# A change to a kernel

A Trainium2 kernel in Tile. Each change is traced through the code before it is run; then its result is given, and at the end why.

## The inputs

From the reference program:

~~~python
D_MODEL = 1024
BATCH = 1
SEQ = 1024
DEPTH = 1
SSM_WIDTH = D_MODEL // 2
SSM_GROUP = 16
SSM_GROUPS = SSM_WIDTH // SSM_GROUP
SSM_STATE = 64
DT_MIN = 0.001
DT_MAX = 0.1
HEAD_DIM = 64
HEADS_PER_GROUP = 4
ATTN_PATTERNS = ((128, 1), (512, 4), (2048, 16))
N_HEADS = HEADS_PER_GROUP * len(ATTN_PATTERNS)
ATTN_WIDTH = N_HEADS * HEAD_DIM
ATTN_OUT_WIDTH = HEADS_PER_GROUP * HEAD_DIM
ROPE_THETA = 10000.0
N_BRANCHES = 2
IN_WIDTH = SSM_WIDTH + 3 * ATTN_WIDTH + N_BRANCHES * D_MODEL
D_FF = -(-8 * D_MODEL // (3 * 256)) * 256
CONV_WIDTH = 3
LN_EPS = 1e-5
NEG_INF = -1e30
DEEPNORM_ALPHA = (2 * DEPTH) ** 0.25
DEEPNORM_BETA = (8 * DEPTH) ** -0.25
kernel_name = "hybrid_s5_dilated_attn_convffn_deepnorm"
~~~

The reference program's inputs, by name, type and shape:

~~~text
x: float32 [1, 1024, 1024]
positions: int32 [1, 1024]
w_in: float32 [1, 1024, 4864]
b_in: float32 [1, 4864]
ssm_lam_re: float32 [1, 2, 32, 64]
ssm_lam_im: float32 [1, 2, 32, 64]
ssm_log_dt: float32 [1, 2, 32]
ssm_b_re: float32 [1, 2, 32, 64, 16]
ssm_b_im: float32 [1, 2, 32, 64, 16]
ssm_c_re: float32 [1, 2, 32, 16, 64]
ssm_c_im: float32 [1, 2, 32, 16, 64]
ssm_d: float32 [1, 512]
w_glu_v: float32 [1, 512, 1024]
w_glu_g: float32 [1, 512, 1024]
w_attn_br: float32 [1, 256, 1024]
w_out: float32 [1, 1024, 1024]
ln1_g: float32 [1, 1024]
ln1_b: float32 [1, 1024]
w_up: float32 [1, 1024, 5632]
conv_w: float32 [1, 3, 5632]
conv_b: float32 [1, 5632]
w_down: float32 [1, 2816, 1024]
ln2_g: float32 [1, 1024]
ln2_b: float32 [1, 1024]
~~~

## The kernel

This version passes the check below. Parts that the changes do not touch are left out, as marked.

~~~python
import math
from contextlib import ExitStack
import numpy as np
import concourse.bass as bass
from concourse import mybir
F32 = mybir.dt.float32
F32R = mybir.dt.float32r
I32 = mybir.dt.int32
AF = mybir.ActivationFunctionType
ALU = mybir.AluOpType
PSUM = bass.MemoryType.PSUM
DRAM = bass.MemoryType.DRAM
P = 128
S = 1024
D = 1024
KT = 8
NG = 32
NST = 64
NCH = 16
SSMW = 512
HD = 64
NFF = 22
ALPHA = 2.0 ** 0.25
EPS = 1e-5
RMAGIC = 12582912.0
NEG = -1e30
TCK = {"schedule_with_timeline_sim": True}
DILS = (1, 4, 16)
LAG = 3
GATES0 = 8
KEEP = 5
def _parts(value, bits, n):
    out, rest = [], value
    for _ in range(n - 1):
        e = math.floor(math.log2(abs(rest))) - bits + 1
        p = math.floor(rest / 2.0 ** e) * 2.0 ** e
        out.append(p)
        rest -= p
    out.append(float(np.float32(rest)))
    return out
PI_PARTS = _parts(math.pi, 8, 4)
TWO_PI_PARTS = [2.0 * p for p in PI_PARTS]
INV_PI = float(np.float32(1.0 / math.pi))
INV_2PI = float(np.float32(0.5 / math.pi))
TWO_PI_DN = float(np.nextafter(np.float32(2.0 * math.pi), np.float32(0)))
if TWO_PI_DN * 0.5 > math.pi:
    TWO_PI_DN = float(np.nextafter(np.float32(TWO_PI_DN), np.float32(0)))
PI_DN = float(np.nextafter(np.float32(math.pi), np.float32(0)))
_OUTS = [((S, D), "float32")]
# ... lines 50 to 67 left out
def prepare(inp):
# ... lines 69 to 77 left out
    def ftiles(m):
        n = m.shape[1] // P
        return c(m.reshape(-1, P, n, P).transpose(2, 1, 0, 3).reshape(n, P, -1))
    o["wq"] = ftiles(w[:, 512:1280])
    o["wk"] = ftiles(w[:, 1280:2048])
# ... lines 83 to 89 left out
    o["lam"] = c(np.tile(np.concatenate(lam, axis=1), (2, 1)))
# ... lines 91 to 107 left out
class K:
    def __init__(self, tc, A, out, dbg=None):
        self.tc, self.nc, self.A, self.out, self.dbg = tc, tc.nc, A, out, dbg or {}
        self.pinned = False
    def pool(self, name, bufs, space=bass.MemoryType.SB, side=None):
        return self.tc.tile_pool(name=name, bufs=bufs, space=space, side=side, reuse_waits="tile")
    def tt(self, out, a, b, op, eng=None):
        (eng or self.nc.vector).tensor_tensor(out, a, b, op)
    def ts(self, out, a, s1, op0, s2=None, op1=None, eng=None):
        e = eng or self.nc.vector
        if op1 is None:
            e.tensor_scalar(out, a, s1, None, op0)
        else:
            e.tensor_scalar(out, a, s1, s2, op0, op1)
    def stt(self, out, a, s, b, op0, op1):
        self.nc.vector.scalar_tensor_tensor(out, a, s, b, op0, op1)
    def act(self, out, a, f, **kw):
        self.nc.scalar.activation(out, a, f, **kw)
    def split(self, raw, hi, lo, lo_eng):
        self.act(hi, raw, AF.Copy)
        lo_eng.tensor_tensor(lo, raw, hi.bitcast(F32), ALU.subtract)
    def load_w(self, src, eng=None, keep=None):
        nc, r = self.nc, self.ring
        raw = r.tile([P, 1024], F32, tag="raw", name="raw")
        nc.sync.dma_start(raw, src)
        if keep:
            self.n_kept = getattr(self, "n_kept", 0) + 1
        hi, lo = ((keep.tile([P, 1024], F32R, name=f"w{t}{self.n_kept}") if keep else r.tile([P, 1024], F32R, tag=t, name=f"w{t}"))
                  for t in ("hi", "lo"))
        self.split(raw, hi, lo, eng or nc.gpsimd)
        return hi, lo
    def mm(self, *args, **kw):
        self.pin(self.nc.tensor.matmul(*args, **kw))
    def transpose(self, out, a):
        self.pin(self.nc.tensor.transpose(out, a, self.ident))
    def pin(self, ins):
        if self.pinned:
            self.tc.keep_in_program_order(ins)
    def mm3_steps(self, ps, terms):
        n = len(terms)
        for i, (ah, al, bh, bl) in enumerate(terms):
            self.mm(ps, ah, bh, start=(i == 0), stop=False)
            yield
            self.mm(ps, ah, bl, start=False, stop=False)
            yield
            self.mm(ps, al, bh, start=False, stop=(i == n - 1))
            yield
    def mm3(self, ps, terms):
        for _ in self.mm3_steps(ps, terms):
            pass
    def rint(self, out, a):
        self.ts(out, a, RMAGIC, ALU.add, RMAGIC, ALU.subtract)
    def run(self, upto="all"):
        tc, nc, A = self.tc, self.nc, self.A
        with ExitStack() as ctx:
            cst = ctx.enter_context(self.pool("cst", 1))
            self.ring = ctx.enter_context(self.pool("ring", 3))
            dram = ctx.enter_context(tc.tile_pool(name="dram", bufs=1, space=DRAM))
            self.gd = [dram.tile([P, S], F32, name=f"gd{i}") for i in range(16)]
            self.qkd = [dram.tile([192, S], F32, name=f"qkd{i}") for i in range(12)]
            self.csd = [dram.tile([P, 256], F32, name=f"csd{i}") for i in range(3)]
            self.vd = [dram.tile([S, 256], F32, name=f"vd{i}") for i in range(3)]
            self.zd = [dram.tile([P, 1024], F32, name=f"zd{i}") for i in range(4)]
            self.hd = [dram.tile([P, D], F32, name=f"hd{i}") for i in range(8)]
            self.kd = [dram.tile([P, 240], F32, name=f"kd{i}") for i in range(8)]
            self.atd = [dram.tile([S, 264], F32, name=f"atd{i}") for i in range(2)]
            cbig = cst.tile([P, 320 + 3 * P], F32, name="cbig")
            self.csm = csm = cst.tile([P, 8], F32, name="csm")
# ... lines 176 to 183 left out
            with ExitStack() as cx:
# ... lines 185 to 188 left out
                for k in range(KT):
                    self.xh.append(xp.tile([P, S], F32R, name=f"xh{k}"))
                    self.xl.append(xp.tile([P, S], F32R, name=f"xl{k}"))
# ... lines 192 to 195 left out
                        self.feature_tile(A["wk"][2 * gi + pr], self.bq[:, 6 + 2 * gi + pr:7 + 2 * gi + pr], self.qkd[6 + 2 * gi + pr])
# ... lines 197 to 202 left out
                def gates():
                    for i in range(GATES0, 16):
                        yield from self.feature_steps(A["wg"][i], self.bg[:, i:i + 1], self.gd[i], i == 15)
                self.attention_phase(atp, gates(), (16 - GATES0) * 48)
            mp = right.enter_context(self.pool("mp", 1, side="right"))
            self.mh = mp.tile([P, KT, S], F32R, name="mh")
            self.ml = mp.tile([P, KT, S], F32R, name="ml")
# ... lines 210 to 212 left out
    def feature_tile(self, *args):
        for _ in self.feature_steps(*args):
            pass
    def feature_steps(self, src, bias, dst, last=False):
        nc = self.nc
        wh, wl = self.load_w(src)
        wh, wl = (t.rearrange("p (k f) -> p k f", k=KT) for t in (wh, wl))
        cols = [slice(512 * h, 512 * h + 512) for h in range(2)]
        pss = [self.psg.tile([P, 512], F32, tag="a", name="psg") for _ in range(2)]
        steps = [self.mm3_steps(pss[h], [(wh[:, k], wl[:, k], self.xh[k][:, cols[h]], self.xl[k][:, cols[h]]) for k in range(KT)])
                 for h in range(2)]
        if last:
            for _ in range(KT):
                for st in steps:
                    for _ in range(3):
                        next(st)
                        yield
        for h in range(2):
            c, ps = cols[h], pss[h]
            yield from steps[h]
            o = self.gsb.tile([P, 512], F32, tag="g", name="gout")
# ... lines 234 to 241 left out
    def v_tiles(self, gi):
        nc = self.nc
        wv = [self.load_w(self.A["wv"][gi, q]) for q in range(2)]
        wv = [[t.rearrange("p (k f) -> p k f", k=4) for t in w] for w in wv]
        for i in range(0, 8, 2):
            o = self.gsb.tile([P, 2, 256], F32, tag="g", name="vout")
            ps = self.psg.tile([P, 2, 256], F32, tag="a", name="psv")
            for e in range(2):
                c = slice(P * (i + e), P * (i + e) + P)
                self.mm3(ps[:, e], [(self.xh[k][:, c], self.xl[k][:, c], wv[k // 4][0][:, k % 4], wv[k // 4][1][:, k % 4])
                                    for k in range(KT)])
            self.tt(o, ps, self.bv[:, 256 * gi:256 * gi + 256].unsqueeze(1).to_broadcast([P, 2, 256]), ALU.add)
            nc.sync.dma_start(self.vd[gi][P * i:P * i + 2 * P, :].rearrange("(e p) f -> p e f", e=2), o)
    def ssm_phase(self, cs, bp):
        tc, nc, A = self.tc, self.nc, self.A
        co = cs.enter_context(self.pool("co", 1))
        self.utm = co.tile([P, NG, 8, NCH], F32, name="utm")
        wts = {}
        with self.pool("xraw", 1) as xr:
            raws = []
            for q in range(2):
                rw = xr.tile([P, 1024], F32, name=f"rawu{q}")
                raws.append(rw)
                for a in range(4):
                    kt = 4 * q + a
                    c = slice(256 * a, 256 * a + 256)
                    nc.sync.dma_start(rw[:, c], A["wu"][0, q][:, c])
                    rx = xr.tile([P, S], F32, name=f"rawx{kt}")
                    raws.append(rx)
                    if kt == 0:
                        for h in range(2):
                            cc = slice(512 * h, 512 * h + 512)
                            nc.sync.dma_start(rx[:, cc], A["xT"][kt][:, cc])
                    else:
                        nc.sync.dma_start(rx, A["xT"][kt])
            bud = co.tile([P, 2, SSMW], F32, name="bud")
            lam = co.tile([P, 2, 64], F32, name="lam")
            ldt = co.tile([P, 64], F32, name="ldt")
# ... lines 280 to 282 left out
            for q in range(2):
                hi = self.ring.tile([P, 1024], F32R, tag="hi", name="uhi")
                lo = self.ring.tile([P, 1024], F32R, tag="lo", name="ulo")
                wts[0, q] = hi, lo
                for a in range(4):
                    kt = 4 * q + a
                    c = slice(256 * a, 256 * a + 256)
                    nc.vector.tensor_copy(hi[:, c], raws[5 * q][:, c])
                    self.tt(lo[:, c], raws[5 * q][:, c], hi[:, c].bitcast(F32), ALU.subtract)
                    for h in range(2 if kt == 0 else 1):
                        cc = slice(512 * h, 512 * h + 512) if kt == 0 else slice(0, S)
                        self.split(raws[5 * q + 1 + a][:, cc], self.xh[kt][:, cc], self.xl[kt][:, cc], nc.vector)
        nc.sync.dma_start(self.cbig, A["cbig"])
# ... lines 296 to 298 left out
        bqg = bp.tile([P, 28], F32, name="bqg")
        self.bq, self.bg = bqg[:, 0:12], bqg[:, 12:28]
        self.bv = bp.tile([P, 768], F32, name="bvt")
# ... lines 302 to 304 left out
        with self.pool("psu", 4, space=PSUM) as psu:
            def evac(s2, half, ps):
                c = slice(256 * half, 256 * half + 256)
                for j in range(2):
                    self.tt(self.utm[:, 16 * half:16 * half + 16, 2 * s2 + j], ps[:, j].rearrange("p (g c) -> p g c", c=NCH),
                            bub[:, c].rearrange("p (g c) -> p g c", c=NCH), ALU.add)
            def lhs(t, kt, s):
                return t[kt][:, 7 - s::8]
            ps = [psu.tile([P, 2, 256], F32, tag="u", name=f"psu{i}") for i in range(4)]
            for kt in range(8):
                wh, wl = (t.rearrange("p (a n) -> p a n", a=4)[:, kt % 4] for t in wts[0, kt // 4])
                for s in range(8):
                    o = ps[s // 2][:, s % 2]
                    a, b = lhs(self.xh, kt, s), lhs(self.xl, kt, s)
                    st = kt == 0 and s % 2 == 0
                    nc.tensor.matmul(o, a, wh, start=st, stop=False, skip_group_check=True)
                    nc.tensor.matmul(o, a, wl, start=False, stop=False, skip_group_check=True)
# ... lines 322 to 324 left out
            for q in range(2):
                wts[1, q] = self.load_w(A["wu"][1, q])
            for s2 in range(4):
                pt = psu.tile([P, 2, 256], F32, tag="u", name="psu_b")
                for j in range(2):
                    terms = []
                    for kt in range(8):
                        wh, wl = (t.rearrange("p (a n) -> p a n", a=4)[:, kt % 4] for t in wts[1, kt // 4])
                        s = 2 * s2 + j
                        terms.append((lhs(self.xh, kt, s), lhs(self.xl, kt, s), wh, wl))
# ... lines 335 to 341 left out
        for cb in range(4):
            z = self.late.tile([P, 8, P], F32, tag="z", name="z", bufs=1)
# ... lines 344 to 347 left out
            for h in range(2):
                zt = self.late.tile([P, 4, P], F32, tag="zt", name="zt", bufs=1)
                pt = pst.tile([P, 4, P], F32, tag="t", name="psz")
# ... lines 351 to 354 left out
    def coefficients(self, co, lre, lim, ldt):
        ts, tt, stt = self.ts, self.tt, self.stt
        nc = self.nc
        n_ = [0]
        def t(shape=(P, 64), dt=F32):
            n_[0] += 1
            return self.tmp.tile(list(shape), dt, tag=f"c{n_[0]}", name=f"c{n_[0]}")
        self.tmpx = self.pool("ctmp", 1, side="right")
        self.tmp = self.tmpx.__enter__()
        def exp_parts(x0, lo, hi, need_e, need_m1):
# ... lines 365 to 367 left out
            self.rint(n, n)
            stt(r, n, -0.693359375, x, ALU.mult, ALU.add)
            stt(r, n, 2.12194440e-4, r, ALU.mult, ALU.add)
            ts(p, r, 1.0 / 362880.0, ALU.mult)
            for k in (40320.0, 5040.0, 720.0, 120.0, 24.0, 6.0):
                stt(p, p, 1.0 / k, r, ALU.add, ALU.mult)
            stt(p, p, 0.5, r, ALU.add, ALU.mult)
            tt(em, p, r, ALU.mult)
            tt(em, em, r, ALU.add)
# ... lines 377 to 381 left out
            for src, dst in ((n1, s1), (n, s2)):
                ts(dst, src, 127.0, ALU.add, 8388608.0, ALU.mult)
                nc.vector.tensor_copy(ii, dst)
                nc.vector.tensor_copy(dst, ii.bitcast(F32))
            e = m1 = None
            if need_e:
                e = t()
                stt(e, em, 1.0, s1, ALU.add, ALU.mult)
                tt(e, e, s2, ALU.mult)
            if need_m1:
# ... lines 392 to 406 left out
        self.rho = co.tile([P, 64], F32, name="rho")
        nc.vector.tensor_copy(self.rho, e8)
        n, r, r2, e, d = t(), t(), t(), t(), t()
        ts(n, y, INV_PI, ALU.mult)
        self.rint(n, n)
        stt(r, n, -PI_PARTS[0], y, ALU.mult, ALU.add)
        stt(r, n, -PI_PARTS[1], r, ALU.mult, ALU.add)
        rl = t()
        nc.vector.memset(rl, 0.0)
# ... lines 416 to 430 left out
        for k in (13, 11, 9, 7, 5, 3):
            sg = 1.0 if (k // 2) % 2 == 0 else -1.0
            stt(sn, sn, sg / f(k), r2, ALU.add, ALU.mult)
        stt(sn, sn, 1.0, r, ALU.add, ALU.mult)
        ts(cn, r2, 1.0 / f(16), ALU.mult)
        for k in (14, 12, 10, 8, 6, 4, 2):
            sg = 1.0 if (k // 2) % 2 == 0 else -1.0
            stt(cn, cn, sg / f(k), r2, ALU.add, ALU.mult)
        ts(cn, cn, 1.0, ALU.add)
        s2, cx, am1, ar, ai = t(), t(), t(), t(), t()
        stt(s2, sn, 2.0, sn, ALU.mult, ALU.mult)
        ts(cx, s2, -1.0, ALU.mult, 1.0, ALU.add)
        tt(am1, em1, cx, ALU.mult)
        tt(am1, am1, s2, ALU.subtract)
        ts(ar, am1, 1.0, ALU.add)
        stt(ai, sn, 2.0, cn, ALU.mult, ALU.mult)
        tt(ai, ai, ex, ALU.mult)
        den, kr, ki, q = t(), t(), t(), t()
# ... lines 449 to 460 left out
        self.fh = fh = co.tile([P, 64], F32, name="fh")
        self.fl = fl = co.tile([P, 64], F32, name="fl")
        ts(fh, r, INV_PI, ALU.mult)
        ts(fh, fh, 192.0, ALU.add, 192.0, ALU.subtract)
        for part in PI_PARTS:
            stt(r, fh, -part, r, ALU.mult, ALU.add)
        tt(r, r, rl, ALU.add)
        ts(fl, r, INV_PI, ALU.mult)
        for z in (fh, fl):
            ts(z[:, 32:64], z[:, 32:64], -1.0, ALU.mult)
        self.pk = [co.tile([P, 8, 64], F32, name=f"pk{i}") for i in range(2)]
        self.pq = [co.tile([P, 9, 64], F32, name=f"pq{i}") for i in range(2)]
        up, dn = slice(0, 64), slice(64, 128)
        a0, b0 = self.pk[0][:, 0], self.pk[1][:, 0]
        nc.vector.tensor_copy(a0[up], kr[up])
# ... lines 476 to 490 left out
        self.rotary_tables(t)
        self.tmpx.__exit__(None, None, None)
    def rotary_tables(self, t):
        nc, ts = self.nc, self.ts
# ... lines 495 to 502 left out
        for part in TWO_PI_PARTS:
            self.stt(an, nn, -part, an, ALU.mult, ALU.add)
        ts(an, an, PI_DN, ALU.min, -PI_DN, ALU.max)
        for i, z in ((1, -1.0), (2, 1.0)):
# ... lines 507 to 513 left out
    def ssm_u8(self, b, blk, pst, dsk):
        nc = self.nc
        pt = pst.tile([P, 4, P], F32, tag="t", name="psu8")
        for g in range(4):
            nc.tensor.transpose(pt[:, g], self.utm[:, 4 * b + g].rearrange("p s c -> p (s c)"), self.ident)
        u8 = self.late.tile([P, 4, P], F32, tag="u8", name="u8")
        self.act(u8, pt, AF.Copy)
        du = self.late.tile([P, 4, 8, NCH], F32, tag="du", name="du")
        dv = dsk[:, 64 * b:64 * b + 64].rearrange("p (g c) -> p g c", g=4).unsqueeze(2).to_broadcast([P, 4, 8, NCH])
        nc.gpsimd.tensor_tensor(du, self.utm[:, 4 * b:4 * b + 4], dv, ALU.mult)
        return u8, du
    def ssm_block(self, b, blk, pst, pss, psy, u8, du, zv):
        nc, tt, ts = self.nc, self.tt, self.ts
        gp = nc.gpsimd
        up, dn = slice(0, 64), slice(64, 128)
        sgn = self.csm[:, 2:3]
        bc = blk.tile([P, 4, 2, 4, NCH], F32, tag="bc", name="bc")
        for h in range(2):
            nc.scalar.dma_start(bc[64 * h:64 * h + 64].rearrange("p a d g c -> p (a d g c)"), self.A["bc"][b])
        X, CA, XB = {}, {}, {}
        for d in range(2):
            c0 = 32 * d + 4 * b
            cols = slice(c0, c0 + 4)
            def outer(pw, vec, m, rev):
                v = pw[:, ::-1] if rev else pw
                v = v[:, 0:m, cols].rearrange("p l g -> p g l").unsqueeze(3)
                w = bc[:, vec, d].unsqueeze(2)
                return v.to_broadcast([P, 4, m, NCH]), w.to_broadcast([P, 4, m, NCH])
            for which, m, pw, v1, v2 in ((0, 8, self.pk, 0, 1), (1, 9, self.pq, 2, 3)):
                o = (self.late if which else blk).tile([P, 4, m, NCH], F32, tag=f"X{which}{d}", name=f"X{which}{d}", bufs=1 + which)
                q = blk.tile([P, 4, 9, NCH], F32, tag="Xq", name="Xq", bufs=1)[:, :, 0:m]
# ... lines 545 to 554 left out
            xb = blk.tile([P, 4, 2, NCH], F32, tag=f"XB{d}", name=f"XB{d}", bufs=1)
# ... lines 556 to 558 left out
        pk = pst.tile([P, 4, P], F32, tag="t", name="psk")
# ... lines 560 to 564 left out
        kp = blk.tile([P, 240], F32, tag="kp", name="kp", bufs=1)
# ... lines 566 to 569 left out
        M = self.late.tile([P, 4, P], F32, tag="M", name="M")
# ... lines 571 to 574 left out
        for d in range(2):
            pt = pst.tile([P, 4, P], F32, tag="t", name="pst")
            for g in range(4):
                nc.tensor.transpose(pt[:, g], X[d][:, g].rearrange("p a c -> p (a c)"), self.ident)
            win[d] = blk.tile([P, 4, P], F32, tag=f"win{d}", name=f"win{d}", bufs=1)
            self.act(win[d], pt, AF.Copy)
        st = {}
        for d in range(2):
            c0 = 32 * d + 4 * b
            k8 = self.k8.unsqueeze(1).to_broadcast([P, 4, P])
            fh = self.fh[:, c0:c0 + 4].unsqueeze(2).to_broadcast([P, 4, P])
            fl = self.fl[:, c0:c0 + 4].unsqueeze(2).to_broadcast([P, 4, P])
            th = blk.tile([P, 4, P], F32, tag="th", name="th", bufs=1)
            t2 = blk.tile([P, 4, P], F32, tag="t2", name="t2", bufs=1)
            SS = blk.tile([P, 4, P], F32, tag="SS", name="SS")
# ... lines 590 to 597 left out
            CC = blk.tile([P, 4, P], F32, tag="CC", name="CC")
# ... lines 599 to 601 left out
            ps = pss.tile([P, 4, P], F32, tag="s", name="pss")
            for g in range(4):
                nc.tensor.matmul(ps[:, g], win[d][:, g], u8[:, g], start=True, stop=True)
            w1 = blk.tile([P, 4, P], F32, tag="w1", name="w1")
            w2 = blk.tile([P, 4, P], F32, tag="w2", name="w2")
# ... lines 607 to 611 left out
            for g in range(4):
                rho = self.rho[:, c0 + g:c0 + g + 1].to_broadcast([P, P])
                v = slice(None, None, -1) if d else slice(None)
                nc.vector.tensor_tensor_scan(w[:, g, v], rho, w1[:, g, v], 0.0, ALU.mult, ALU.add)
            tt(w2[up], w[dn], SS[dn], ALU.mult)
            tt(w2[dn], w[up], SS[up], ALU.mult)
            (nc.vector if b == 7 else gp).tensor_tensor(w1, w1, CC, ALU.mult)
            sr = self.late.tile([P, 4, P + 2], F32, tag=f"sr{d}", name=f"sr{d}", bufs=1)
# ... lines 620 to 623 left out
        py = psy.tile([P, 4, P], F32, tag="y", name="psy")
# ... lines 625 to 632 left out
    def attention_phase(self, atp, filler, n_filler):
        tc, nc, A, tt = self.tc, self.nc, self.A, self.tt
        gp = nc.gpsimd
        self.at = atp.tile([P, 2, S], F32, name="at")
        with ExitStack() as cx:
            ac = cx.enter_context(self.pool("ac", 1))
            rp = cx.enter_context(self.pool("rp", 6))
            qp = cx.enter_context(self.pool("qp", 2))
            wk = cx.enter_context(self.pool("awk", 2))
            w3 = cx.enter_context(self.pool("aw3", 3))
            pss = cx.enter_context(self.pool("psS", 2, space=PSUM))
            psp = cx.enter_context(self.pool("psP", 2, space=PSUM))
            pso = cx.enter_context(self.pool("psO", 2, space=PSUM))
            COS = ac.tile([P, S], F32, name="cos")
            SIN = ac.tile([P, S], F32, name="sin")
# ... lines 648 to 651 left out
            def prepare_group(gi):
# ... lines 653 to 655 left out
                for which, off in (("k", 6), ("q", 0)):
                    ro = qp.tile([P, 2, S], F32, tag=which, name=which)
                    for pr in range(2):
                        src = self.qkd[off + 2 * gi + pr]
                        src = src.rearrange("(h r) t -> h r t", h=2)
                        for z in range(2):
                            c = slice(512 * z, 512 * z + 512)
                            qb = rp.tile([P, 512], F32, tag="qb", name="qb")
                            nc.sync.dma_start(qb, src[:, 0:64, c])
                            qs = rp.tile([P, 512], F32, tag="qb", name="qs")
# ... lines 666 to 672 left out
                vt = qp.tile([P, 9, 256], F32, tag="v", name="v")
# ... lines 674 to 688 left out
            for t in range(n_units + 5):
                if t < n_units:
                    gi, i, u = 2 - t // 16, t % 16 // 2, t % 2
                    if t % 16 == 6 and gi > 0:
                        with tc.issue_after(self.rope_load):
                            groups[gi - 1] = prepare_group(gi - 1)
                    if u == 0:
                        st = w3.tile([P, 264], F32, tag="st", name="st")
                        po = pso.tile([P, 4, HD], F32, tag="o", name="pso")
                    parts[t] = self.attend(gi, i, u, groups[gi], st, po, wk, w3, pss, psp)
                for b in (t, t - 1, t - 2, t - 4):
                    if b in parts and next(parts[b], "end") == "end":
                        del parts[b]
                while done < (t + 1) * n_filler // (n_units + 4) and next(filler, "end") != "end":
                    done += 1
            for _ in filler:
                pass
            self.pinned = False
    def attend(self, gi, i, u, group, st, po, wk, w3, pss, psp):
# ... lines 708 to 730 left out
        n = hi - lo
        r = slice(64 * u, 64 * u + 64)
        ps = pss.tile([P, 2, 256], F32, tag="S", name="psS")
        for e in range(2):
            self.mm(ps[:, e, 0:n], q[r, e, q0:q0 + P], k[r, e, lo:hi], start=True, stop=True,
                             skip_group_check=True)
        sm = wk.tile([P, 2, 256], F32, tag="sm", name="sm", bufs=3)
        nm = w3.tile([P, 2], F32, tag="nm", name="nm")
# ... lines 739 to 748 left out
        pp = psp.tile([P, 2, 2, P], F32, tag="p", name="psp")
        pt = w3.tile([P, 2, 2, P], F32, tag="pt", name="pt")
        for e in range(2):
            for ci, (c0, cn, _) in enumerate(chunks):
                self.transpose(pp[0:cn, ci, e], sm[:, e, c0:c0 + cn])
        ranges = ([(slice(0, len(chunks)), chunks[0][1])] if len({cn for _, cn, _ in chunks}) == 1 else
                  [(slice(ci, ci + 1), cn) for ci, (_, cn, _) in enumerate(chunks)])
        for cs, cn in ranges:
            if u == 0:
# ... lines 758 to 761 left out
        for e in range(2):
            h = u + 2 * e
            for ci, (c0, cn, vi) in enumerate(chunks):
                self.mm(po[:, h], pt[0:cn, ci, e], vt[0:cn, vi, HD * h:HD * h + HD],
                                 start=(ci == 0), stop=(ci == len(chunks) - 1), skip_group_check=True)
        if u == 0:
            return
        if d != 1:
            self.act(st[:, 0:256], po.rearrange("p h e -> p (h e)"), AF.Copy)
            dst = self.atd[gi - 1]
            if d == 4:
# ... lines 773 to 777 left out
        else:
            acc = self.combine(i, st, po, wk, w3)
            yield
            self.attention_out(i, acc, psp)
    def combine(self, i, st, po, wk, w3):
        nc, tt = self.nc, self.tt
        scale = HD ** -0.5
        og = wk.tile([P, 2, 264], F32, tag="og", name="og", bufs=1)
        for g in range(2):
            nc.sync.dma_start(og[:, g], self.atd[g][P * i:P * i + P, :])
        mx = w3.tile([P, 4], F32, tag="mx", name="mx")
        tt(mx, st[:, 256:260], og[:, 0, 256:260], ALU.max)
        tt(mx, mx, og[:, 1, 256:260], ALU.max)
        e = w3.tile([P, 3, 4], F32, tag="e", name="e")
        dn = w3.tile([P, 3, 4], F32, tag="dn", name="dn")
# ... lines 793 to 803 left out
        acc = wk.tile([P, 4, HD], F32, tag="acc", name="acc", bufs=1)
        t2 = wk.tile([P, 4, HD], F32, tag="acc2", name="acc2", bufs=1)
        def w(g):
            return e[:, g].unsqueeze(2).to_broadcast([P, 4, HD])
        tt(acc, po, w(0), ALU.mult)
        for g in (1, 2):
            tt(t2, src[g][:, 0:256].rearrange("p (h e) -> p h e", h=4), w(g), ALU.mult)
            tt(acc, acc, t2, ALU.add)
        return acc
    def attention_out(self, i, acc, psp):
        ps = psp.tile([P, 512], F32, tag="p", name="psat")
        for j in range(2):
            self.transpose(ps[:, P * j:P * j + P], acc[:, 2 * j:2 * j + 2].rearrange("p h e -> p (h e)"))
        c = slice(P * i, P * i + P)
        v = ps[:, 0:256].rearrange("p (j t) -> p j t", j=2)
        self.act(self.at[:, :, c], v, AF.Copy)
    def layer_norm(self, r, g, b, wk, done, cols=(slice(0, 512), slice(512, 1024))):
        nc = self.nc
        st = wk.tile([P, 4, 6], F32, tag="bst", name="bst")
        n = len(cols)
        for h, c in enumerate(cols):
            nc.vector.bn_stats(st[:, h], r[:, c])
        mv = wk.tile([P, 2], F32, tag="mv", name="mv")
        nc.vector.bn_aggr(mv, st[:, 0:n])
        sd = wk.tile([P, 1], F32, tag="sd", name="sd")
        self.act(sd, mv[:, 1:2], AF.Sqrt, bias=self.csm[:, 5:6])
        nc.vector.reciprocal(sd, sd)
        for h in range(2):
            c = slice(512 * h, 512 * h + 512)
            self.stt(r[:, c], r[:, c], mv[:, 0:1], g[:, c], ALU.subtract, ALU.mult)
            self.stt(r[:, c], r[:, c], sd, b[:, c], ALU.mult, ALU.add)
            done(h, c)
    def mix_phase(self):
        nc, A, tt = self.nc, self.A, self.tt
        with ExitStack() as cx:
# ... lines 839 to 841 left out
            zp = cx.enter_context(self.pool("zp", 2))
            wk = cx.enter_context(self.pool("gwk", 2))
            pa = cx.enter_context(self.pool("pa", 3, space=PSUM, side="right"))
            zh, zl = [], []
            for cb in range(4):
                zh.append(zt.tile([P, S], F32R, name=f"zh{cb}"))
                zl.append(zt.tile([P, S], F32R, name=f"zl{cb}"))
            ath = zt.tile([P, 2, S], F32R, name="ath")
            atl = zt.tile([P, 2, S], F32R, name="atl")
            first = self.load_w(A["wglu"][0])
            zi = []
            for cb in range(4):
                zi.append((zp if cb % 2 == 0 else self.ring).tile([P, S], F32, tag="zi" if cb % 2 == 0 else "raw", name="zi"))
                nc.sync.dma_start(zi[cb], self.zd[cb])
            for h in range(2):
                for cb in range(4):
# ... lines 858 to 861 left out
                    else:
                        self.act(a, v, AF.Copy)
                    tt(b, v, a.bitcast(F32), ALU.subtract, nc.gpsimd if cb % 2 else None)
            sp, ab = {}, {}
            def glu(j):
                wh, wl = first if j == 0 else self.load_w(A["wglu"][j])
                wh, wl = (t.rearrange("p (k f) -> p k f", k=8) for t in (wh, wl))
                for h in range(2):
                    c = slice(512 * h, 512 * h + 512)
                    sg = wk.tile([P, 512], F32, tag="sg", name="sg", bufs=3)
                    nc.sync.dma_start(sg, self.gd[j][:, c])
                    self.act(sg, sg, AF.Sigmoid)
                    ps = {}
                    for m in (1, 0):
                        ps[m] = self.psg.tile([P, 512], F32, tag="a", name=f"psv{m}")
                        self.mm3(ps[m], [(wh[:, 4 * m + k], wl[:, 4 * m + k], zh[k][:, c], zl[k][:, c]) for k in range(4)])
                    gg = wk.tile([P, 512], F32, tag="gg", name="gg")
                    self.act(gg, ps[1], AF.Sigmoid)
                    tt(gg, ps[0], gg, ALU.mult)
                    sp[j, h] = spp.tile([P, 512], F32, tag="sp", name="sp")
                    nc.gpsimd.tensor_tensor(sp[j, h], gg, sg, ALU.mult)
            def mix(j):
                if j % 4 == 0:
                    raw = self.ring.tile([P, 1024], F32, tag="raw", name="abr")
                    nc.sync.dma_start(raw, A["wab"][j // 4])
                    ah = abp.tile([P, 4, 2, P], F32R, name="abh")
                    al = abp.tile([P, 4, 2, P], F32R, name="abl")
                    self.split(raw, ah.rearrange("p a b f -> p (a b f)"), al.rearrange("p a b f -> p (a b f)"), nc.gpsimd)
                    ab[0] = ah, al
                if j == 0:
                    for h in range(2):
                        c = slice(512 * h, 512 * h + 512)
                        self.split(self.at[:, :, c], ath[:, :, c], atl[:, :, c], nc.vector)
                ah, al = ab[0]
                for h in range(2):
                    c = slice(512 * h, 512 * h + 512)
                    ga = wk.tile([P, 512], F32, tag="ga", name="ga", bufs=3)
                    nc.sync.dma_start(ga, self.gd[8 + j][:, c])
                    self.act(ga, ga, AF.Sigmoid)
                    pb = pa.tile([P, 512], F32, tag="a", name="psab")
                    self.mm3(pb, [(ah[:, j % 4, k], al[:, j % 4, k], ath[:, k, c], atl[:, k, c]) for k in range(2)])
                    tt(ga, pb, ga, ALU.mult)
                    nc.gpsimd.tensor_tensor(ga, ga, sp[j, h], ALU.add)
                    self.split(ga, self.mh[:, j, c], self.ml[:, j, c], nc.vector)
            for j in range(KT + LAG):
                if j < KT:
                    glu(j)
                if j >= LAG:
                    mix(j - LAG)
    def ffn(self, right):
        tc, nc, A, tt = self.tc, self.nc, self.A, self.tt
        mh, ml = self.mh, self.ml
        with ExitStack() as ch:
            chh = ExitStack()
            hp = chh.enter_context(self.pool("hp", 1))
            hh = hp.tile([P, KT, S], F32R, name="hh")
            hl = hp.tile([P, KT, S], F32R, name="hl")
            with ExitStack() as cx:
                wk = cx.enter_context(self.pool("owk", 4))
                lw = cx.enter_context(self.pool("lw", 1))
                pt = cx.enter_context(self.pool("ptr", 2, space=PSUM))
                po = [cx.enter_context(self.pool(f"po{z}", 1, space=PSUM)) for z in range(6)]
                bank = {0: 0, 1: 2, 2: 4, 3: 0, 4: 2, 5: 4, 6: 0, 7: 2}
                gb = lw.tile([P, 2, D], F32, name="lngb")
                for z in range(2):
                    nc.sync.dma_start(gb[:, z], A["ln"][z:z + 1].partition_broadcast(P))
                for tiles in ((0, 1, 2), (3, 4, 5), (6, 7)):
                    ps = {(i, n): po[bank[i] + n].tile([P, 512], F32, tag="o", name="pso") for i in tiles for n in range(2)}
                    w = {}
                    for k, i in self.order(KT, tiles):
                        if k not in w:
                            w[k] = self.load_w(A["wo"][k], nc.vector if k % 4 == 3 else None)
                        self.mm_rows(ps, i, k, KT, mh[:, k, P * i:P * i + P], ml[:, k, P * i:P * i + P], w[k])
                    for i in tiles:
                        r = wk.tile([P, D], F32, tag="r", name="r")
                        nc.sync.dma_start(r, A["x"][P * i:P * i + P, :])
                        for n in range(2):
                            c = slice(512 * n, 512 * n + 512)
                            self.stt(r[:, c], r[:, c], ALPHA, ps[i, n], ALU.mult, ALU.add)
                        def transposed(q, c):
                            nc.sync.dma_start(self.hd[i][:, c], r[:, c])
                            tr = pt.tile([P, 4, P], F32, tag="t", name="ptr")
                            for j in range(4):
                                k = 4 * q + j
                                nc.tensor.transpose(tr[:, j], r[:, P * k:P * k + P], self.ident)
                            v = [m[:, 4 * q:4 * q + 4, P * i:P * i + P] for m in (hh, hl)]
                            self.act(v[0], tr, AF.Copy)
                            tt(v[1], tr, v[0].bitcast(F32), ALU.subtract)
                        self.layer_norm(r, gb[:, 0], gb[:, 1], wk, transposed)
            right.close()
            gp_ = ch.enter_context(self.pool("gpool", 1, side="right"))
            G = gp_.tile([P, NFF, S], F32, name="G")
            with ExitStack() as cu:
                wk = cu.enter_context(self.pool("uwk", 2))
                cwp = cu.enter_context(self.pool("cwp", 1))
                pu = [cu.enter_context(self.pool(f"pu{z}", 1, space=PSUM)) for z in range(4)]
                cw = cwp.tile([P, NFF * 8], F32, name="cwt")
                nc.scalar.dma_start(cw, A["cw"])
                for j in range(NFF):
                    ws, ps, cv = [], [], []
                    for m in range(2):
                        wh, wl = self.load_w(A["wup"][j, m])
                        ws.append([t.rearrange("p (k f) -> p k f", k=KT) for t in (wh, wl)])
                        ps.append(pu[(3, 1, 2, 0)[(2 * j + m) % 4]].tile([P, S], F32, tag="u", name="psup"))
                    for h in range(2):
                        c = slice(512 * h, 512 * h + 512)
                        for m in range(2):
                            wh, wl = ws[m]
                            self.mm3(ps[m][:, c], [(wh[:, k], wl[:, k], hh[:, k, c], hl[:, k, c]) for k in range(KT)])
                    for m in range(2):
                        w0 = 8 * j + 4 * m
                        y = wk.tile([P, S], F32, tag=f"cv{m}", name="cv")
                        self.act(y, ps[m], AF.Identity, scale=cw[:, w0 + 1:w0 + 2], bias=cw[:, w0 + 3:w0 + 4])
                        self.stt(y[:, 1:S], ps[m][:, 0:S - 1], cw[:, w0:w0 + 1], y[:, 1:S], ALU.mult, ALU.add)
                        self.stt(y[:, 0:S - 1], ps[m][:, 1:S], cw[:, w0 + 2:w0 + 3], y[:, 0:S - 1], ALU.mult, ALU.add)
                        cv.append(y)
                    self.act(cv[0], cv[0], AF.Gelu)
                    tt(G[:, j], cv[0], cv[1], ALU.mult)
            chh.close()
            with ExitStack() as cd:
                wk = cd.enter_context(self.pool("dwk", 2))
                lw = cd.enter_context(self.pool("lw2", 1))
                po = [cd.enter_context(self.pool(f"po{z}", 1, space=PSUM)) for z in range(8)]
                gb = lw.tile([P, 2, D], F32, name="lngb2")
                for z in range(2):
                    nc.sync.dma_start(gb[:, z], A["ln"][2 + z:3 + z].partition_broadcast(P))
                bank = {0: 0, 1: 6, 2: 2, 3: 4, 4: 0, 5: 6, 6: 2, 7: 4}
                kept = {}
                for tiles in ((0, 1, 2), (3, 4, 5), (6, 7)):
                    ps = {(i, n): po[bank[i] + n].tile([P, 512], F32, tag="o", name="pso2") for i in tiles for n in range(2)}
                    wd = P * len(tiles)
                    t0 = P * tiles[0]
                    w = {}
                    def operands(k):
                        if k in w:
                            return w[k]
                        if k < NFF - KEEP:
                            wts = self.load_w(A["wd"][k], nc.vector if len(tiles) == 2 and k % 3 == 2 else None)
                        else:
                            if k not in kept:
                                kept[k] = self.load_w(A["wd"][k], None, lw)
                            wts = kept[k]
                        if k == 0 and t0 == 0:
                            a = self.ring.tile([P, 384], F32R, tag="hi", name="ghi0")
                            b = self.ring.tile([P, 384], F32R, tag="lo", name="glo0")
                        else:
                            a = wk.tile([P, 384], F32R, tag="ghi", name="ghi", bufs=KEEP + 1)
                            b = wk.tile([P, 384], F32R, tag="glo", name="glo", bufs=KEEP + 1)
                        self.split(G[:, k, t0:t0 + wd], a[:, 0:wd], b[:, 0:wd], nc.vector)
                        w[k] = wts, a, b
                        return w[k]
                    def rows(i, k, cols=(slice(0, 512), slice(512, 1024))):
                        wts, a, b = operands(k)
                        c = slice(P * (i - tiles[0]), P * (i - tiles[0]) + P)
                        self.mm_rows(ps, i, k, NFF, a[:, c], b[:, c], wts, cols)
                    end = range(NFF - KEEP, NFF)
                    for k, i in self.order(NFF - KEEP, tiles, KEEP):
                        rows(i, k)
                    for i in tiles:
                        cut = (0, 512, 768, 1024) if i == 7 else (0, 512, 1024)
                        cols = [slice(c0, c1) for c0, c1 in zip(cut, cut[1:])]
                        if i == 7:
                            for c in cols:
                                for k in end:
                                    rows(i, k, (c,))
                        else:
                            for k in end:
                                rows(i, k)
                        r = wk.tile([P, D], F32, tag="r2", name="r2")
                        nc.sync.dma_start(r, self.hd[i])
                        for c in cols:
                            self.stt(r[:, c], r[:, c], ALPHA, ps[i, c.start // 512][:, c.start % 512:(c.stop - 1) % 512 + 1], ALU.mult, ALU.add)
                        def store(h, c):
                            nc.sync.dma_start(self.out[P * i:P * i + P, c], r[:, c])
                        self.layer_norm(r, gb[:, 0], gb[:, 1], wk, store, cols)
    @staticmethod
    def order(n, tiles, after=0):
        for k0 in range(0, n, 2):
            ks = range(k0, min(k0 + 2, n))
            if k0 == 0 or (k0 + 2 >= n and not after):
                yield from ((k, i) for i in tiles for k in ks)
            else:
                yield from ((k, i) for k in ks for i in tiles)
    def mm_rows(self, ps, i, k, n, ah, al, w, cols=(slice(0, 512), slice(512, 1024))):
        mm = self.nc.tensor.matmul
        for c in cols:
            o = ps[i, c.start // 512][:, c.start % 512:(c.stop - 1) % 512 + 1]
            mm(o, ah, w[0][:, c], start=(k == 0), stop=False, skip_group_check=True)
            mm(o, ah, w[1][:, c], start=False, stop=False, skip_group_check=True)
            mm(o, al, w[0][:, c], start=False, stop=(k == n - 1), skip_group_check=True)
def kernel(**inputs):
    import concourse.bacc as bacc
    import concourse.tile as tile
    from concourse.bass_utils import run_bass_kernel_spmd
    arrays = prepare(inputs)
    nc = bacc.Bacc("TRN2", target_bir_lowering=False, num_devices=1)
    A = {n: nc.dram_tensor(n, a.shape, mybir.dt.from_np(a.dtype), kind="ExternalInput").ap() for n, a in arrays.items()}
    shape, dtype = _OUTS[0]
    out = nc.dram_tensor("out_0_dram", shape, mybir.dt.from_np(np.dtype(dtype)), kind="ExternalOutput").ap()
# ... lines 1061 to 1065 left out
~~~

## The check

Each version is built for the chip and then run in the instruction-level simulator with its race detector on. The run must end, and the outputs must be finite and agree with the reference within bounds. A version can fail by a data race, a semaphore race, a deadlock, NaN or inf, wrong values, a read of memory that it has not written, or a refusal by the build. The simulator fills memory that was never written with NaN and refuses most reads of bytes that still belong to an earlier tile. Tile gives a tile its slot at its first write; tiles of one tag take their slots in the order in which the code first writes them, while other ready work may be reordered; a deadlock over slots is found when the kernel is built.

## Change 1, to the kernel above

~~~diff
--- before.py
+++ after.py
@@ -926,18 +926,18 @@
                 for z in range(2):
                     nc.sync.dma_start(gb[:, z], A["ln"][z:z + 1].partition_broadcast(P))
                 for tiles in ((0, 1, 2), (3, 4, 5), (6, 7)):
-                    ps = {(i, n): po[bank[i] + n].tile([P, 512], F32, tag="o", name="pso") for i in tiles for n in range(2)}
+                    halves = [slice(0, 512), slice(512, 1024)]
+                    ps = {(i, c.start): po[bank[i] + n].tile([P, 512], F32, tag="o", name="pso") for i in tiles for n, c in enumerate(halves)}
                     w = {}
                     for k, i in self.order(KT, tiles):
                         if k not in w:
                             w[k] = self.load_w(A["wo"][k], nc.vector if k % 4 == 3 else None)
-                        self.mm_rows(ps, i, k, KT, mh[:, k, P * i:P * i + P], ml[:, k, P * i:P * i + P], w[k])
+                        self.mm_rows(ps, i, k, KT, mh[:, k, P * i:P * i + P], ml[:, k, P * i:P * i + P], w[k], halves)
                     for i in tiles:
                         r = wk.tile([P, D], F32, tag="r", name="r")
                         nc.sync.dma_start(r, A["x"][P * i:P * i + P, :])
-                        for n in range(2):
-                            c = slice(512 * n, 512 * n + 512)
-                            self.stt(r[:, c], r[:, c], ALPHA, ps[i, n], ALU.mult, ALU.add)
+                        for c in halves:
+                            self.stt(r[:, c], r[:, c], ALPHA, ps[i, c.start], ALU.mult, ALU.add)
                         def transposed(q, c):
                             nc.sync.dma_start(self.hd[i][:, c], r[:, c])
                             tr = pt.tile([P, 4, P], F32, tag="t", name="ptr")
@@ -985,22 +985,29 @@
                 gb = lw.tile([P, 2, D], F32, name="lngb2")
                 for z in range(2):
                     nc.sync.dma_start(gb[:, z], A["ln"][2 + z:3 + z].partition_broadcast(P))
-                bank = {0: 0, 1: 6, 2: 2, 3: 4, 4: 0, 5: 6, 6: 2, 7: 4}
+                bank = {0: 6, 1: 2, 2: 4, 3: 0, 4: 6, 5: 2, 6: 4, 7: 0}
                 kept = {}
                 for tiles in ((0, 1, 2), (3, 4, 5), (6, 7)):
-                    ps = {(i, n): po[bank[i] + n].tile([P, 512], F32, tag="o", name="pso2") for i in tiles for n in range(2)}
+                    cut = {i: (0, 512, 768, 1024) if i == 7 else (0, 512, 1024) for i in tiles}
+                    cut = {i: [slice(c0, c1) for c0, c1 in zip(z, z[1:])] for i, z in cut.items()}
+                    banks = {i: (0, 1, 6) if i == 7 else (bank[i], bank[i] + 1) for i in tiles}
+                    ps = {(i, c.start): po[n].tile([P, 512], F32, tag="o", name="pso2")[:, 0:c.stop - c.start]
+                          for i in tiles for c, n in zip(cut[i], banks[i])}
                     wd = P * len(tiles)
                     t0 = P * tiles[0]
-                    w = {}
+                    w, wts = {}, {}
                     def operands(k):
                         if k in w:
                             return w[k]
-                        if k < NFF - KEEP:
-                            wts = self.load_w(A["wd"][k], nc.vector if len(tiles) == 2 and k % 3 == 2 else None)
-                        else:
-                            if k not in kept:
-                                kept[k] = self.load_w(A["wd"][k], None, lw)
-                            wts = kept[k]
+                        for z in range(k, (3 if t0 else 2) if k == 0 else k + 1):
+                            if z in wts:
+                                continue
+                            if z < NFF - KEEP:
+                                wts[z] = self.load_w(A["wd"][z], nc.vector if len(tiles) == 2 and z % 3 == 2 else None)
+                            else:
+                                if z not in kept:
+                                    kept[z] = self.load_w(A["wd"][z], None, lw)
+                                wts[z] = kept[z]
                         if k == 0 and t0 == 0:
                             a = self.ring.tile([P, 384], F32R, tag="hi", name="ghi0")
                             b = self.ring.tile([P, 384], F32R, tag="lo", name="glo0")
@@ -1008,20 +1015,18 @@
                             a = wk.tile([P, 384], F32R, tag="ghi", name="ghi", bufs=KEEP + 1)
                             b = wk.tile([P, 384], F32R, tag="glo", name="glo", bufs=KEEP + 1)
                         self.split(G[:, k, t0:t0 + wd], a[:, 0:wd], b[:, 0:wd], nc.vector)
-                        w[k] = wts, a, b
+                        w[k] = wts[k], a, b
                         return w[k]
-                    def rows(i, k, cols=(slice(0, 512), slice(512, 1024))):
-                        wts, a, b = operands(k)
+                    def rows(i, k, cols=None):
+                        wk_, a, b = operands(k)
                         c = slice(P * (i - tiles[0]), P * (i - tiles[0]) + P)
-                        self.mm_rows(ps, i, k, NFF, a[:, c], b[:, c], wts, cols)
+                        self.mm_rows(ps, i, k, NFF, a[:, c], b[:, c], wk_, cols or cut[i])
                     end = range(NFF - KEEP, NFF)
                     for k, i in self.order(NFF - KEEP, tiles, KEEP):
                         rows(i, k)
                     for i in tiles:
-                        cut = (0, 512, 768, 1024) if i == 7 else (0, 512, 1024)
-                        cols = [slice(c0, c1) for c0, c1 in zip(cut, cut[1:])]
                         if i == 7:
-                            for c in cols:
+                            for c in cut[i]:
                                 for k in end:
                                     rows(i, k, (c,))
                         else:
@@ -1029,11 +1034,11 @@
                                 rows(i, k)
                         r = wk.tile([P, D], F32, tag="r2", name="r2")
                         nc.sync.dma_start(r, self.hd[i])
-                        for c in cols:
-                            self.stt(r[:, c], r[:, c], ALPHA, ps[i, c.start // 512][:, c.start % 512:(c.stop - 1) % 512 + 1], ALU.mult, ALU.add)
+                        for c in cut[i]:
+                            self.stt(r[:, c], r[:, c], ALPHA, ps[i, c.start], ALU.mult, ALU.add)
                         def store(h, c):
                             nc.sync.dma_start(self.out[P * i:P * i + P, c], r[:, c])
-                        self.layer_norm(r, gb[:, 0], gb[:, 1], wk, store, cols)
+                        self.layer_norm(r, gb[:, 0], gb[:, 1], wk, store, cut[i])
     @staticmethod
     def order(n, tiles, after=0):
         for k0 in range(0, n, 2):
@@ -1042,10 +1047,10 @@
                 yield from ((k, i) for i in tiles for k in ks)
             else:
                 yield from ((k, i) for k in ks for i in tiles)
-    def mm_rows(self, ps, i, k, n, ah, al, w, cols=(slice(0, 512), slice(512, 1024))):
+    def mm_rows(self, ps, i, k, n, ah, al, w, cols):
         mm = self.nc.tensor.matmul
         for c in cols:
-            o = ps[i, c.start // 512][:, c.start % 512:(c.stop - 1) % 512 + 1]
+            o = ps[i, c.start]
             mm(o, ah, w[0][:, c], start=(k == 0), stop=False, skip_group_check=True)
             mm(o, ah, w[1][:, c], start=False, stop=False, skip_group_check=True)
             mm(o, al, w[0][:, c], start=False, stop=(k == n - 1), skip_group_check=True)
~~~

### Trace

1. The hunks, in order.
 - Output projection in `ffn`: `halves` replaces the numeric index `n`, and `ps` is keyed by `(i, c.start)`. `mm_rows` gets `halves`, and the `stt` loop runs over `halves`. The `bank` table there is unchanged.
 - Down projection, setup: new `bank` table, `cut` built once per group, new `banks`, and `ps` made of sliced bank tiles. Tile 7 takes three PSUM tiles.
 - `operands`: weights go into a dict `wts`. At k == 0 it loads two weight pairs (group one) or three (later groups) from ring tags "raw", "hi", "lo".
 - `w[k] = wts[k], a, b`; `rows` renames its local to `wk_` and defaults to `cut[i]`; the end loop, evacuation and `layer_norm` use `cut[i]`.
 - `mm_rows`: `cols` becomes mandatory and `o = ps[i, c.start]`.

2. Keys in the output projection. Starts are 0 and 512, so `ps` holds `(i, 0)` and `(i, 512)`, from `po[bank[i]]` and `po[bank[i] + 1]`. For i = 0 these are pools 0 and 1; for i = 7, pools 2 and 3, as in the old indexing. `mm_rows` looks up `ps[i, 0]` with `w[0][:, 0:512]`, 512 columns on each side. The `stt` reads the same keys. `transposed(q, c)` has its own `c`, and `layer_norm` is called with its default columns. Is any `mm_rows` call left without `cols`? The two callers are this one and `rows`, and both pass it.

3. Names and scopes in the second hunk. `cut = {i: [...] for i, z in cut.items()}` evaluates the old dict as its outermost iterable and then rebinds; its `z` is local to the comprehension. `wts` in `operands` is only item-assigned, so it is the cell of `ffn`, rebound per group by `w, wts = {}, {}`. `wk_` avoids shadowing the pool `wk`, which `operands` still uses for `wk.tile`. Had `rows` assigned `wk`, only its own local would have changed. Every name has a definition before its use.

4. PSUM shapes. For i other than 7, two slices of width 512 fall on full tiles. For i = 7 the slices are 0:512, 512:768 and 768:1024 on pools 0, 1 and 6, with views of widths 512, 256 and 256. `w[0][:, 512:768]` has 256 columns against an output of 256. In the evacuation, `r[:, 768:1024]` meets `ps[7, 768]`, also 256 wide. VectorE reads one PSUM input there, which is legal.

5. Does any pool get two live tiles? Each `po[z]` has bufs=1.
 - Group one: tile 0 on 6, 7; tile 1 on 2, 3; tile 2 on 4, 5.
 - Group two: tile 3 on 0, 1; tile 4 on 6, 7; tile 5 on 2, 3.
 - Group three: tile 6 on 4, 5; tile 7 on 0, 1, 6.
 Within a group no pool repeats. Across groups: pool 6 goes from tile 0 to 4 to 7, pool 4 from tile 2 to 6, pool 0 from tile 3 to 7. Each earlier holder is evacuated by `stt` in an earlier group of the text, and nothing in that evacuation waits on a later group. The PSUM space remains eight pools of [P, 512] F32, 2048 bytes each, exactly eight banks.

6. Accumulation bits. The Trainium skill's PSUM page says a first-flag matmul clears the written bits of the whole 2 KiB bank over its quadrants. Could the start of one slice of tile 7 wipe another? At k = 0 three starts are issued, one each in banks of pools 0, 1 and 6. They are separate banks, so none touches another's bits. Later k values run with start False, and the end loop, slice by slice, runs k = 17 to 21 with stop at k = 21. Each slice gets k = 0 to 16 in the main loop and 17 to 21 at the end, each once.

7. PE against VectorE on one bank at tile 7. The end loop issues all three slices and then `stt` reads them. Slices 512:768 and 768:1024 now lie in different banks, so a read of one and a write of the other may overlap harmlessly; same-tile reads follow their writes by tracked dependence. The overlap that could have collided is the shared bank of the old code, now gone.

8. Pools over old banks. The last up-projection trip j = 21 uses indices 42 % 4 = 2 and 43 % 4 = 3, so pools `pu2` and `pu0`. Group one of the new table avoids pools 0 and 1. If stacking follows opening order, these overlay `pu0`; in any case the reuse has tracked waits, and the producing work is earlier. No read of an accumulator precedes its start write.

9. Ring slots in group one. The first `rows(0, 0)` calls `operands(0)`: range(0, 2) loads weights 0 and 1, two "hi" and two "lo"; then `ghi0` and `glo0` take the third slot of each. Bufs is 3. `order` then yields (0,0), (1,0), (0,1), (1,1), (0,2), (1,2). At k = 1 the loop finds 1 in `wts` and continues; a and b come from `wk`. Weight 2 is a fourth "hi": it needs weight 0, weight 1 or `ghi0` released, and all their matmuls precede it in that pair. The three slots themselves free up from the last up-projection weights, whose matmuls need nothing from here. No cycle.

10. Ring slots in groups two and three. `t0` is 384 or 768, so range(0, 3) loads weights 0, 1, 2 and fills all three slots. Is a ring slot then needed for a at k = 0? The condition `k == 0 and t0 == 0` fails, so a and b use "ghi" and "glo". Trip k = 2 hits `z in wts`. Weight 3 waits for weight 0, whose last use is (0, 5) or (0, 7), issued earlier. A middle trip, k = 9, loads one pair over weight 6. The last, k = 16, does likewise.

11. The prefetch puts weight 2's `lo` for group three on VectorE (2 % 3 == 2, two tiles) ahead of the split of `G[:, 0]`. It waits for a slot held by group two's weights 14 to 16. Those matmuls need group two's splits, earlier on VectorE, so the wait ends. "raw" has three slots, each freed by its own split.

12. "ghi" has six buffers: five live end operands plus one. For group two, k = 0 takes the free one or a released one, and k = 1 needs a release from the preceding group's end matmuls, all earlier in text. The count per group is one lower only in group one, where k = 0 uses the ring. So `KEEP + 1` holds.

13. Kept weights. Keys 17 to 21 are loaded once in group one through `lw`, five pairs as before; groups two and three copy the references into the fresh `wts`. They are never overwritten, and SBUF growth is nil.

14. `layer_norm(..., cut[i])` passes a list of two or three slices; `bn_stats` uses `st[:, 0:3]` of four. `done` gets the 512 halves, and `store` runs within the same `i`, so late binding does no harm.

15. Weighing: the riskiest new access is the fill of all three ring slots at k = 0; it is closed by `if k == 0 and t0 == 0` together with the order that finishes weight 0 before weight 3. The tile 7 bank split is closed by `(0, 1, 6)` being disjoint from 4, 5. The omitted parts of the kernel are none of the changed lines. The forecast is a pass.

Verdict before the run: it passes the check (chance of passing: 92 in 100).

### Result

The version passed the check.

## Why change 1 passed

A near version deadlocked:

~~~text
DeadlockException: Deadlock detected!
Tile r2_11438 (needed by I-11439, InstDMACopy from kernel.py::1036) is waiting for a slot of tag 'r2' (without tag= or offset=, a tile's tag is its name) of pool 'dwk' (bufs=2); all of that tag's slots are held by r2_11342, r2_11390.
Tile ghi0_10804 (needed by I-10806, InstActivation from kernel.py::125) is waiting for a slot of tag 'hi' of pool 'ring' (bufs=3); all of that tag's slots are held by whi_10788, whi_10794, whi_10800.
[cut]
~~~

From that version to this one:

~~~diff
--- before.py
+++ after.py
@@ -986,10 +986,10 @@
                 for z in range(2):
                     nc.sync.dma_start(gb[:, z], A["ln"][2 + z:3 + z].partition_broadcast(P))
-                bank = {0: 0, 1: 6, 2: 2, 3: 4, 4: 0, 5: 6, 6: 2, 7: 4}
+                bank = {0: 6, 1: 2, 2: 4, 3: 0, 4: 6, 5: 2, 6: 4, 7: 0}
                 kept = {}
                 for tiles in ((0, 1, 2), (3, 4, 5), (6, 7)):
                     cut = {i: (0, 512, 768, 1024) if i == 7 else (0, 512, 1024) for i in tiles}
                     cut = {i: [slice(c0, c1) for c0, c1 in zip(z, z[1:])] for i, z in cut.items()}
-                    banks = {i: (4, 5, 0) if i == 7 else (bank[i], bank[i] + 1) for i in tiles}
+                    banks = {i: (0, 1, 6) if i == 7 else (bank[i], bank[i] + 1) for i in tiles}
                     ps = {(i, c.start): po[n].tile([P, 512], F32, tag="o", name="pso2")[:, 0:c.stop - c.start]
                           for i in tiles for c, n in zip(cut[i], banks[i])}
@@ -1000,5 +1000,5 @@
                         if k in w:
                             return w[k]
-                        for z in range(k, 3 if k == 0 else k + 1):
+                        for z in range(k, (3 if t0 else 2) if k == 0 else k + 1):
                             if z in wts:
                                 continue
~~~

The riskiest place is the first call of `operands(0)` in group one. Ring tag "hi" has three slots, and there `if k == 0 and t0 == 0:` puts `ghi0` in that tag as well. A weight's slot frees only after its matmuls, and every matmul of weight 0 takes `ghi0` or `glo0`.

This version loads `range(k, (3 if t0 else 2) if k == 0 else k + 1)`. With `t0 == 0` that is weights 0 and 1, so `ghi0` gets the third slot. Weight 2 comes as the fourth "hi" after (0,0), (1,0), (0,1), (1,1), (0,2), (1,2), so a slot can be released. With `t0` at 384 or 768 three weights fill the ring, but the operand then comes from "ghi" in `wk`.

The near version had `range(k, 3 if k == 0 else k + 1)` for every group. Its message shows the result: `ghi0_10804` waits for tag 'hi', held by `whi_10788`, `whi_10794`, `whi_10800`, the three preloaded weights. None can be released without `ghi0`. The `r2_11438` wait is likely downstream. The deciding rule, slots at first write in code order and held until the last use, is Tile's slot rule, and the message confirms it.

On a chip. No chip run of this version is shown, and a pass in the simulator leaves that open.

The trace in hindsight. The forecast was right. Step 9 decided it: two weights, then `ghi0` in the third slot, with weight 2 as the fourth "hi"; step 10 shows why three weights fit in later groups. Step 7 is false in "The overlap that could have collided is the shared bank of the old code": there both column slices lay in one PSUM tile, and Tile serializes two engines on one bank within a tensor, so they could not collide. Step 8 rested on a guess about stacking ("If stacking follows opening order"). The build settles the doubts on ring slots and "ghi" slots, and the pass settles in the simulator the doubt on PSUM reuse.

To carry over. When a prefetch adds tiles to a tag that also holds an operand those tiles' consumers need, count the tag's first writes in code order up to that operand and check that it gets a slot before any release depends on it.
